# A change to a kernel

A Trainium2 kernel in Tile. Each change is traced through the code before it is run; then its result is given, and at the end why.

## The inputs

From the reference program:

~~~python
D_MODEL = 1024
BATCH = 1
SEQ = 512
DEPTH = 1
N_MIXERS = 4
QBLOCK = 128
NORM_EPS = 1e-6
NEG_BIG = -1e30
F32 = jnp.float32
DA_HEADS = 8
DA_HEAD_DIM = 64
DA_IN_WIDTH = 3 * DA_HEADS * 2 * DA_HEAD_DIM
NSA_HEADS = 16
NSA_KV_GROUPS = 2
NSA_HEAD_DIM = 64
NSA_QBLOCK = 64
CMP_BLOCK = 32
CMP_STRIDE = 16
CMP_HIDDEN = 256
SEL_BLOCK = 64
N_SELECT = 8
WINDOW = 512
NSA_IN_WIDTH = NSA_HEADS * NSA_HEAD_DIM + 6 * NSA_KV_GROUPS * NSA_HEAD_DIM + 3 * NSA_HEADS
GDN_HEADS = 8
GDN_HEAD_DIM = 128
GDN_CHUNK = 64
GDN_IN_WIDTH = 4 * GDN_HEADS * GDN_HEAD_DIM + 2 * GDN_HEADS
CONV_WIDTH = 4
LRU_WIDTH = D_MODEL
LRU_BLOCKS = 4
LRU_C = 8.0
N_GROUPS = 4
EXPERTS_PER_GROUP = 4
N_EXPERTS = N_GROUPS * EXPERTS_PER_GROUP
TOP_K_IN_GROUP = 2
D_EXPERT = 512
CTX_LEN = 256
GRID_W = 64
F_WIDTH = D_MODEL // 2
F_GROUPS = 4
F_GROUP_DIM = F_WIDTH // F_GROUPS
HEAD_DIM = 64
NA_WIDTH = D_MODEL - F_WIDTH
NA_HEADS = NA_WIDTH // HEAD_DIM
MIX_WIDTH = F_WIDTH + NA_WIDTH
WIN_ROWS_MAX = 8
def setup_inputs(seed=0):
    out = dict(first_inputs(seed))
    for name, value in second_inputs(seed + 1).items():
        if name != "x":
            out[name + "_2"] = value
    return out
def setup_inputs(seed=0):
    import zlib
    import numpy as np
    out = dict(_drawn_inputs(seed))
    spreads = {}
    factors = {'norm_ffn': 2.993,
     'da_q_norm': 4.668,
     'da_k_norm': 3.983,
     'da_lambda_q1': 2.874,
     'da_lambda_k2': 7.724,
     'da_subln': 3.412,
     'moe_b_group': 4.564,
     'moe_b_router': 8.0,
     'ctx_2': 2.855,
     'norm_g_2': 7.559,
     'b_ada_2': 3.702,
     'q_norm_g_2': 8.0,
     'k_norm_g_2': 8.0,
     'rel_bias_2': 40.174}
    for name, (base, spread) in spreads.items():
        noise = np.random.default_rng([zlib.crc32(name.encode()), seed]).standard_normal(out[name].shape)
        drawn = base * np.exp(spread * noise) if base else spread * noise
        out[name] = jnp.asarray(drawn.astype(out[name].dtype))
    for name, factor in factors.items():
        out[name] = (out[name] * factor).astype(out[name].dtype)
    return out
~~~

## The kernel

This version passes the check below. Parts that the changes do not touch are left out, as marked.

~~~python
import math
from contextlib import ExitStack
import numpy as np
import concourse.bass as bass
import concourse.tile as tile
from concourse import mybir
from concourse._compat import with_exitstack
F16 = mybir.dt.float16
F32 = mybir.dt.float32
I32 = mybir.dt.int32
AF = mybir.ActivationFunctionType
ALU = mybir.AluOpType
AX = mybir.AxisListType
PSUM = bass.MemoryType.PSUM
DRAM = bass.MemoryType.DRAM
P = 128
T = 512
D = 1024
NT = 4
KD = 8
EPS = 1e-6
NEG = -1e30
SW = 256.0
NE = 16
CAP = 96
NHALF = 257
def _table(items):
    t, n = {}, 0
    for name, w in items:
        t[name] = (n, n + w)
        n += w
    return t, n
COLS, NSMALL = _table((("qg", 1), ("kg", 1), ("subln", 1), ("q2g", 1), ("k2g", 1), ("g2", 8), ("cx", 8), ("cc", 8),
                       ("bada", 24), ("lam", 256), ("rb", 20), ("wr", 160), ("gffn", 8)))
CC, NCST = _table((("ident", 128), ("tri", 128), ("iota", CAP), ("g16", NE), ("e96", NE), ("sel", 2),
# ... lines 36 to 39 left out
    def put(name, a):
        c[:, CC[name][0]:CC[name][1]] = np.broadcast_to(np.asarray(a, np.float32), (P, CC[name][1] - CC[name][0]))
# ... lines 42 to 76 left out
def _window(rel):
    q = np.arange(P)
    k = np.arange(256)
    dr = k[None, :] % 8 - q[:, None] % 8 + 7
    dc = np.clip(k[None, :] // 8 - 8 - q[:, None] // 8, -15, 15) + 15
    return rel[:, dr, dc].transpose(1, 0, 2).reshape(P, 8 * 256)
@with_exitstack
def block_kernel(ctx: ExitStack, tc: tile.TileContext, a, out, dbg=None):
    nc = tc.nc
    const = ctx.enter_context(tc.tile_pool(name="const", bufs=1))
    big = ctx.enter_context(tc.tile_pool(name="big", bufs=1))
    wk = ctx.enter_context(tc.tile_pool(name="wk", bufs=1))
    tiny = ctx.enter_context(tc.tile_pool(name="tiny", bufs=3))
    psm = ctx.enter_context(tc.tile_pool(name="psm", bufs=3, space=PSUM))
    pst = ctx.enter_context(tc.tile_pool(name="pst", bufs=2, space=PSUM))
    pss = ctx.enter_context(tc.tile_pool(name="pss", bufs=3, space=PSUM))
    dram = ctx.enter_context(tc.tile_pool(name="dram", bufs=1, space=DRAM))
    def bank(kind, name):
        return {"mm": psm, "tp": pst, "sc": pss}[kind].tile([P, 512], F32, tag=kind, name=name)
    def slot(name):
        return big.tile([P, 4096], F32, tag="slot", bufs=9, name=name)
    def xslot(name):
        return slot(name)
    def w4(name, dt=F32):
        t = wk.tile([P, D], F32, tag="w4", bufs=5, name=name)
        return t if dt == F32 else t.bitcast(dt)
    def w2(name):
        return wk.tile([P, 512], F32, tag="w2", bufs=6, name=name)
    def sqt(name):
        return wk.tile([P, 512], F32, tag="sq", bufs=2, name=name)
    def h15(name):
        return wk.tile([P, 768], F16, tag="h15", bufs=5, name=name)
    def mm(o, lhsT, rhs, start, stop):
        nc.tensor.matmul(o, lhsT=lhsT, rhs=rhs, start=start, stop=stop)
    def mm3(o, lh, ll, rh, rl, first, last):
        mm(o, lh, rh, first, False)
        mm(o, lh, rl, False, False)
        mm(o, ll, rh, False, last)
    def stt(o, in0, sc, in1, op0=ALU.mult, op1=ALU.add):
        return nc.vector.scalar_tensor_tensor(o, in0, sc, in1, op0=op0, op1=op1)
    def hilo(h, l, src, scale=1.0):
        nc.scalar.activation(h, src, AF.Copy, scale=scale)
        if isinstance(scale, float) and scale == 1.0:
            return nc.vector.tensor_tensor(l, src, h, op=ALU.subtract)
        return stt(l, src, scale, h, op1=ALU.subtract)
    x_in = xslot("x_in").rearrange("p (t d) -> p t d", t=NT)
    cst = const.tile([P, NCST], F32, name="cst")
    gmixB = w4("gmixB")
    sm = const.tile([P, NSMALL], F32, name="sm")
    def S(name, i=0, n=1):
        lo = COLS[name][0]
        return sm[:, lo + i:lo + i + n]
    def K(name, i=0, n=None):
        lo, hi = CC[name]
        return cst[:, lo + i:(hi if n is None else lo + i + n)]
    ident = K("ident")
    mhalf = const.tile([P, 8], F32, name="mhalf")
    nc.gpsimd.memset(mhalf, -0.5)
    def load(src, name, width=4096, parts=1, q=None, between=()):
        t = slot(name)
        v = t[:, :width].rearrange("p (k n) -> p k n", k=src.shape[1])
        n = src.shape[1] // parts
        for i in range(parts):
            (q or nc.sync).dma_start(v[:, i * n:(i + 1) * n], src[:, i * n:(i + 1) * n])
            if i < len(between):
                between[i]()
        return t
    def cols(w, c):
        return w[:, c * 512:(c + 1) * 512].rearrange("(k p) n -> p k n", p=P)
    def rsqrt(ss, n, mult, eps, name):
        u = tiny.tile([P, n], F32, tag=f"rs{n}", name=name + "u")
        nc.vector.tensor_scalar(u, ss, mult, eps, op0=ALU.mult, op1=ALU.add)
        r = tiny.tile([P, n], F32, tag=f"rr{n}", name=name + "r")
        nc.gpsimd.tensor_tensor(r, u, mhalf[:, :n], op=ALU.pow)
        return r
    def row_rstd(src, name):
        ss = tiny.tile([P, 1], F32, tag="ss", name=name + "ss")
        junk = sqt(name + "j").bitcast(F16)
        nc.scalar.activation(junk, src, AF.Square, accum_out=ss)
        return rsqrt(ss, 1, 1.0 / D, EPS, name)
    def transpose_to(o, in_, n=P):
        nc.tensor.transpose(o, in_, ident[:n, :n])
    def flip_half(src, h, l, t, nm, scale, g):
        pt = bank("tp", f"{nm}{t}{g}")
        for k in range(4):
            transpose_to(pt[:, k * P:(k + 1) * P], src[:, (g * 4 + k) * P:(g * 4 + k + 1) * P])
        o = (slice(None), slice(g * 4, g * 4 + 4), slice(t * P, (t + 1) * P))
        hilo(h[o], l[o], pt.rearrange("p (k t) -> p k t", k=4), scale)
    def flip_rows(src, h, l, t, nm, scale):
        for g in range(2):
            flip_half(src, h, l, t, nm, scale, g)
    class Fill:
        def __init__(self, gen, total):
            self.gen, self.total, self.done, self.live = gen, total, 0, True
        def step(self, n=1):
            for _ in range(n):
                if self.live:
                    try:
                        next(self.gen)
                        self.done += 1
                    except StopIteration:
                        self.live = False
        def upto(self, frac):
            while self.live and self.done < frac * self.total:
                self.step()
        def drain(self):
            while self.live:
                self.step()
    def run_all(*gens):
        for g in gens:
            for _ in g:
                pass
    class Weights:
        def __init__(self, src, name, scale=SW, parts=1, pieces=4, width=4096, dst=None, q=None, between=(), pool=()):
            self.pool = pool
            self.r = load(src, name, width, parts, q, between)
            self.s = dst
            self.name, self.scale, self.pieces, self.width, self.i = name, scale, pieces, width, 0
        def piece(self, n=1):
            for _ in range(n):
# ... lines 197 to 202 left out
                h, l, r = self.s[:, 0, c], self.s[:, 1, c], self.r[:, c]
                if self.i in self.pool:
                    nc.scalar.activation(r, r, AF.Copy, scale=self.scale)
                    nc.scalar.activation(h, r, AF.Copy)
                    nc.gpsimd.tensor_tensor(l, r, h, op=ALU.subtract)
                else:
                    hilo(h, l, r, self.scale)
                self.i += 1
        @property
        def w(self):
            self.piece(self.pieces)
            v = self.s.rearrange("p v (k n) -> p v k n", n=512)
            return v[:, 0], v[:, 1]
    DQ = 1.0 / (64.0 * SW)
    def heads_norm(ps, o, name, desc):
        sq = sqt(name + "sq")
        nc.scalar.activation(sq, ps, AF.Square)
        ss = tiny.tile([P, 8], F32, tag="ss8", name=name + "ss8")
        nc.vector.reduce_sum(ss, sq.rearrange("p (h d) -> p h d", d=64), axis=AX.X)
        r = rsqrt(ss, 8, 1.0 / 64, EPS / (desc * desc), name)
        return lambda: nc.vector.tensor_tensor(o.rearrange("p (h d) -> p h d", d=64), ps.rearrange("p (h d) -> p h d", d=64),
                                               r[:, :, None].to_broadcast([P, 8, 64]), op=ALU.mult)
    def pairs_T(nats, gain, th, tl, name):
        n = len(nats) * P
        for j in range(4):
            pt = bank("tp", f"{name}p{j}")
            for t, nat in enumerate(nats):
                transpose_to(pt[:, t * P:(t + 1) * P], nat[:, j * P:(j + 1) * P])
            hilo(th[:, j, :n], tl[:, j, :n], pt[:, :n], gain(j))
            yield
    def project(ah, al, t, w, name, kk=range(KD), every=KD, dense=False, then=()):
        ps = bank("sc" if dense and (t + dense) % 2 == 0 else "mm", name)
        s = slice(t * P, (t + 1) * P)
        for i, k in enumerate(kk):
            mm3(ps, ah[:, k, s], al[:, k, s], w[0][:, k, :], w[1][:, k, :], k == kk[0], k == kk[-1])
            if i % every == every - 1 and k != kk[-1]:
                yield
                while then:
                    then.pop()()
        return ps
    def proj_heads(ah, al, n, w, gain, th, tl, desc, nm, nxt, every, late, done=None, dense=False, pop=1):
        nats = []
        scale = []
        for t in range(n):
            if t % 2 == 0:
                pair = w4(f"{nm}nat{t}")
            nat = pair[:, (t % 2) * 512:(t % 2) * 512 + 512]
            ps = done[t] if done else (yield from project(ah, al, t, w.w, f"{nm}{t}", every=every, dense=dense, then=scale))
            while scale:
                scale.pop()()
# ... lines 253 to 261 left out
    def proj_plain(ah, al, n, w, evac, nm, nxt, every, late, dense=False):
        for t in range(n):
            ps = yield from project(ah, al, t, w.w, f"{nm}{t}", every=every, dense=dense)
            if t == 0 and late:
                yield from late.pop()
            evac(t, ps)
            if nxt:
                nxt.piece(-(-4 // n))
            yield
    hT = slot("hT").bitcast(F16).rearrange("p (v k t) -> p v k t", v=2, k=KD)
    hTh, hTl = hT[:, 0], hT[:, 1]
    W = {}
    start = ExitStack()
    start.enter_context(tc.manual_schedule())
    def load_x(t):
        nc.sync.dma_start(x_in[:, t, :], a["x"][t * P:(t + 1) * P, :])
# ... lines 278 to 280 left out
    load_x(1)
    W["q0"] = Weights(cols(a["da_w_in"], 0), "wq0", parts=4, between=[lambda: load_x(2), lambda: load_x(3)])
    nc.sync.dma_start(sm, a["small"])
    W["k0"] = Weights(cols(a["da_w_in"], 2), "wk0")
    q0ps = {}
    def x_scale(t):
        rs0[t] = row_rstd(x_in[:, t, :], f"n{t}")
    def x_norm(t):
        stt(x_in[:, t, :], x_in[:, t, :], rs0[t], gmixB, op1=ALU.mult)
    def x_flip(t, g):
        flip_half(x_in[:, t, :], hTh, hTl, t, "hp", 64.0, g)
    def q0_part(t, p):
        if p == 0:
            q0ps[t] = bank("sc" if t == 3 else "mm", f"q0{t}")
        w = W["q0"].s.rearrange("p v (k n) -> p v k n", n=512)
        ts = slice(t * P, (t + 1) * P)
        for k in (2 * p, 2 * p + 1):
            mm3(q0ps[t], hTh[:, k, ts], hTl[:, k, ts], w[:, 0, k, :], w[:, 1, k, :], k == 0, k == KD - 1)
    def x_half(t):
        x_flip(t, 0)
        x_flip(t, 1)
# ... lines 302 to 330 left out
    lp = const.tile([P, 2], F32, name="lp")
# ... lines 332 to 335 left out
    csil = const.tile([P, KD, 32], F32, name="csil")
# ... lines 337 to 339 left out
    le = const.tile([P, 2], F32, name="le")
    nc.scalar.activation(le, lp, AF.Exp)
    lam = const.tile([P, 1], F32, name="lam")
    lt = const.tile([P, 1], F32, name="lt")
    nc.vector.tensor_sub(lt, le[:, 0:1], le[:, 1:2])
    nc.vector.tensor_scalar(lam, lt, 0.2, -1.0, op0=ALU.add, op1=ALU.mult)
    gq = const.tile([P, 8], F32, name="gq")
    gk = const.tile([P, 8], F32, name="gk")
    nc.vector.tensor_scalar(gq, K("gqs"), S("qg"), None, op0=ALU.mult)
    nc.vector.tensor_scalar(gk, K("gks"), S("kg"), None, op0=ALU.mult)
    g2 = const.tile([P, 2], F32, name="g2s")
    nc.vector.tensor_scalar_mul(g2, S("q2g", 0, 2), 16.0)
    wog = const.tile([P, 1], F32, name="wog")
    nc.vector.tensor_scalar_mul(wog, S("subln"), 0.8 * SW)
    tri = const.tile([P, P], F16, name="tri")
    nc.vector.tensor_copy(tri, K("tri"))
    ones = const.tile([P, P], F16, name="ones")
    nc.gpsimd.memset(ones, 1.0)
    misc = const.tile([P, 1152], F32, tag="misc", name="misc_a")
# ... lines 359 to 364 left out
    QK = [None, None]
    def proj_qkv(hf, every, nxt):
        late = []
        qk = QK[hf]
        vh, vl = vx[:, hf, 0], vx[:, hf, 1]
        W[f"v{hf}"] = Weights(cols(a["da_w_in"], 4 + hf), f"wv{hf}")
        yield from proj_heads(hTh, hTl, NT, W[f"q{hf}"], lambda j: gq[:, hf * 4 + j:hf * 4 + j + 1], qk[:, 0], qk[:, 1], DQ,
                              f"q{hf}", W[f"k{hf}"], every, late, None if hf else q0ps, not hf)
        if hf == 0:
            W["q1"] = Weights(cols(a["da_w_in"], 1), "wq1")
        yield from proj_heads(hTh, hTl, NT, W[f"k{hf}"], lambda j: gk[:, hf * 4 + j:hf * 4 + j + 1], qk[:, 2], qk[:, 3], DQ,
                              f"k{hf}", W[f"v{hf}"], every, late, None, 0 if hf else 2)
        if hf == 0:
            W["k1"] = Weights(cols(a["da_w_in"], 3), "wk1")
        def evac(t, ps):
            hilo(vh[:, t, :], vl[:, t, :], ps, 1.0 / SW)
        yield from proj_plain(hTh, hTl, NT, W[f"v{hf}"], evac, f"v{hf}", nxt, every, late, not hf)
    def qkslot(hf):
        QK[hf] = slot(f"qk{hf}").bitcast(F16).rearrange("p (v j t) -> p v j t", v=4, j=4)
    def attention(hf, fill, last=None):
# ... lines 385 to 390 left out
        def scores(h, i):
            n = P * (i + 1)
            nm = f"{hf * 4 + h}{i}"
            pscs = [bank("sc", f"s{nm}{c}") for c in range(2)]
            for step in range(3):
                for c in range(2):
                    r = slice(c * 64, c * 64 + 64)
                    A = (qh, qh, ql)[step]
                    B = (kh, kl, kh)[step]
                    mm(pscs[c][:, :n], A[r, h, i * P:(i + 1) * P], B[r, h, :n], step == 0, step == 2)
            st[h, i] = pscs
        def soft1(h, i):
# ... lines 403 to 406 left out
            if i == 0:
                sums_h[h] = tiny.tile([P, 2, 4], F32, tag="sums", name="sums" + nm)
            sums = sums_h[h]
            pex = []
            for c, ps in enumerate(st[h, i]):
                z = w2(f"z{nm}{c}")
                mx = tiny.tile([P, 1], F32, tag="mx", name=f"mx{nm}{c}")
                nc.vector.tensor_tensor_reduce(out=z[:, :n], in0=ps[:, :n], in1=master[:, 384 - P * i:],
                                               scale=1.0, scalar=-3e38, op0=ALU.add, op1=ALU.max, accum_out=mx)
                nmx = tiny.tile([P, 1], F32, tag="nmx", name=f"nmx{nm}{c}")
# ... lines 417 to 420 left out
        def soft2(h, i):
            n = P * (i + 1)
            nm = f"{hf * 4 + h}{i}"
            pex, sums = st[h, i], sums_h[h]
            rho = tiny.tile([P, 1], F32, tag="rho", name="rho" + nm)
            nc.vector.reciprocal(rho, sums[:, 1, i:i + 1])
            nc.vector.tensor_scalar(rho, rho, sums[:, 0, i:i + 1], lam, op0=ALU.mult, op1=ALU.mult)
            stt(pex[0][:, :n], pex[1][:, :n], rho, pex[0][:, :n])
            st[h, i] = pex[0]
        def flip(h, i):
            n = P * (i + 1)
            nm = f"{hf * 4 + h}{i}"
            pd = st[h, i]
            pt = bank("tp", "pt" + nm)
            for b in range(i + 1):
                transpose_to(pt[:, b * P:(b + 1) * P], pd[:, b * P:(b + 1) * P])
            pth, ptl = h15("pth" + nm), h15("ptl" + nm)
            hilo(pth[:, :n], ptl[:, :n], pt[:, :n], 256.0)
            st[h, i] = (pth, ptl)
        def values(h, i):
            if i == 0:
                pos[h] = bank("mm", f"o{hf * 4 + h}")
            pth, ptl = st.pop((h, i))
            hs = slice(h * P, (h + 1) * P)
            for b in range(i + 1):
                bs = slice(b * P, (b + 1) * P)
                mm3(pos[h][:, i * P:(i + 1) * P], pth[:, bs], ptl[:, bs], vh[:, b, hs], vl[:, b, hs], b == 0, b == i)
        def norm_o(h):
            head = hf * 4 + h
            po = pos[h]
            sq = sqt(f"osq{head}")
            nc.scalar.activation(sq, po, AF.Square)
            ss = tiny.tile([P, 4], F32, tag="oss", name=f"oss{head}")
            nc.vector.reduce_sum(ss, sq.rearrange("p (h d) -> p h d", d=P), axis=AX.X)
            ep = tiny.tile([P, 4], F32, tag="oep", name=f"oep{head}")
            s0 = sums_h[h][:, 0, :]
            stt(ep, s0, EPS * 128.0 * 16384.0 ** 2, s0, op1=ALU.mult)
            nc.vector.tensor_tensor(ss, ss, ep, op=ALU.add)
            r = rsqrt(ss, 4, 65536.0 / (128.0 * 16384.0 ** 2), 0.0, f"or{head}")
            pos[h] = (po, r)
        def scale_o(h):
            head = hf * 4 + h
            po, r = pos[h]
            on = w2(f"on{head}")
            nc.vector.tensor_tensor(on.rearrange("p (h d) -> p h d", d=P), po.rearrange("p (h d) -> p h d", d=P),
                                    r[:, :, None].to_broadcast([P, 4, P]), op=ALU.mult)
            pos[h] = on
        def flip_o(h):
            head = hf * 4 + h
            on = pos.pop(h)
            pt = bank("tp", f"ot{head}")
            for i in range(NT):
                transpose_to(pt[:, i * P:(i + 1) * P], on[:, i * P:(i + 1) * P])
            hilo(oTh[:, head, :].rearrange("p (c r) -> p c r", r=8), oTl[:, head, :].rearrange("p (c r) -> p c r", r=8),
                 pt.rearrange("p (r c) -> p c r", r=8))
        n = len(steps)
        for s in range(n + 4):
            if s < n:
                scores(*steps[s])
            fill.upto((s + 0.4) / (n + 1))
            if s < n:
                soft1(*steps[s])
            if 1 <= s <= n:
                flip(*steps[s - 1])
            if s >= 2 and (s - 2) % 4 == 3 and s - 2 < n:
                norm_o(steps[s - 2][0])
            fill.upto((s + 0.8) / (n + 1))
            if s < n:
                soft2(*steps[s])
            if s >= 3 and (s - 3) % 4 == 3 and s - 3 < n:
                scale_o(steps[s - 3][0])
            if 1 <= s <= n:
                values(*steps[s - 1])
            if last and s > n:
                last(s - n - 1)
            if s >= 4 and (s - 4) % 4 == 3 and s - 4 < n:
                flip_o(steps[s - 4][0])
        fill.drain()
    mod = const.tile([P, 24, 2], F32, name="mod")
    aff = const.tile([P, 2, KD], F32, name="aff")
    def modulation(n):
        r = load(cols(a["w_ada"], n), f"ada{n}").rearrange("p (k n) -> p k n", k=KD)
        yield
        ps = bank("sc", f"adap{n}")
        for k in range(KD):
            j = k % 4
            mm(ps[32 * j:32 * j + 32, :], csil[:, k, :], r[:, k, :], k < 4, k >= 4)
        yield
        ar = sqt(f"ar{n}")
        nc.scalar.activation(ar, ps, AF.Copy)
        yield
        mp = bank("sc", f"modp{n}")
        for q in range(4):
            mm(mp[:, q * 2:q * 2 + 2], ar[:, q * P:(q + 1) * P], K("sel"), True, True)
        nc.vector.tensor_tensor(mod[:, n * 4:n * 4 + 4, :], mp[:, :8].rearrange("p (n v) -> p n v", v=2),
                                S("bada", n * 4, 4)[:, :, None].to_broadcast([P, 4, 2]), op=ALU.add)
        yield
    def modulated():
        ada = {n: modulation(n) for n in range(6)}
        order = (2, 3, 0, 1, 4, 5)
        for n in order[:2]:
            next(ada[n])
        for i in range(6):
            yield from ada[order[i]]
            if i + 2 < 6:
                next(ada[order[i + 2]])
            if i == 3:
                for v in range(2):
                    stt(aff[:, v, :], mod[:, 8:16, v], 1.0, S("g2", 0, 8), op0=ALU.add, op1=ALU.mult)
    qkslot(0)
    side = Fill(modulated(), 18)
    for i, _ in enumerate(proj_qkv(0, 2, None)):
        side.upto((i - 8) / 36)
    side.drain()
    qkslot(1)
    oT = slot("oT").bitcast(F16).rearrange("p (v k t) -> p v k t", v=2, k=KD)
    oTh, oTl = oT[:, 0], oT[:, 1]
    W["q1"].piece(4)
    attention(0, Fill(proj_qkv(1, 2, None), 56))
    D2 = 1.0 / (16.0 * SW)
    ws = []
    XP = slot("XP").rearrange("p (t d) -> p t d", t=NT)
    yps = {}
    def out_part(t, c, half, kk):
        if kk[0] == 0:
            yps[t, c] = bank("sc" if half and c else "mm", f"y{half}{t}{c}")
        s = slice(t * P, (t + 1) * P)
        wh, wl = (v.rearrange("p (k c) n -> p k c n", c=2) for v in ws[half].w)
        for k in kk:
            mm3(yps[t, c], oTh[:, half * 4 + k, s], oTl[:, half * 4 + k, s], wh[:, k, c, :], wl[:, k, c, :], k == 0, k == 3)
    def out_add(t, c):
        cs = slice(c * 512, (c + 1) * 512)
        stt(XP[:, t, cs], yps[t, c], 1.0 / (64.0 * SW), XP[:, t, cs])
    def out_rows(t, c, half):
        out_part(t, c, half, [0, 1])
        if half == 0:
            yield
        out_part(t, c, half, [2, 3])
        out_add(t, c)
        yield
    def spread(col, o, nm):
        for c in range(2):
            ps = bank("mm", f"{nm}{c}")
            for q in range(4):
                mm(ps[:, q * P:(q + 1) * P], col(c * 4 + q).to_broadcast([P, P]), ident, True, True)
            nc.scalar.activation(o[:, c * 512:(c + 1) * 512], ps, AF.Copy)
            yield
    def wout(i):
        return Weights(a["da_w_out"][i * 512:(i + 1) * 512].rearrange("(k p) n -> p k n", p=P), f"wo{i}", wog, pool=range(4) if i else ())
    EW = []
    POOLED = {(0, 0): range(4), (0, 1): range(4), (0, 2): range(4)}
    def ahead(limit, q=None):
        while len(EW) < 3 * NE and sum(w.i < w.pieces for w in EW) < limit:
            e, j = divmod(len(EW), 3)
            nm = ("w_gate", "w_up", "w_down")[j]
            EW.append(Weights(a[nm][e].rearrange("(k p) n -> p k n", p=P), f"{nm}{e}", dst=sdown if j == 2 and e < NE - 2 else None, q=q, pool=POOLED.get((e, j), ())))
    def behind():
        xp = a["x"].rearrange("(r c) d -> c r d", r=8)
        for t in range(NT):
            nc.sync.dma_start(XP[:, t, :], xp[16 * t:16 * t + 16])
        ws.append(wout(1))
        for i in range(8):
            yield from out_rows(i // 2, i % 2, 0)
            if i >= 4:
                ws[1].piece(1)
    ws.append(wout(0))
    ws[0].piece(4)
    sdown = slot("sdown").bitcast(F16).rearrange("p (v n) -> p v n", v=2)
    def split(i, n=1):
        for i in range(i, i + n):
            EW[i // 4].piece()
    def early(i):
        if i == 0:
            ahead(3)
        split((0, 2, 4)[i], (2, 2, 1)[i])
        if i < 2:
            out_part(i, 0, 1, [0, 1, 2])
            out_part(i, 1, 1, [0, 1, 2])
    attention(1, Fill(behind(), 16), early)
    gainB = w4("gainB")
    nc.gpsimd.dma_start(gainB, a["norm_ffn"].partition_broadcast(P))
    nc.gpsimd.tensor_scalar(gainB, gainB, 64.0, None, op0=ALU.mult)
    XSh = const.tile([P, NT * D], F16, tag="late", name="XSh").rearrange("p (t d) -> p t d", t=NT)
    XS = [[XSh[:, t, :], w2(f"XSl{t}").bitcast(F16)] for t in range(NT)]
    y_d = dram.tile([NE * CAP, D], F32, name="y_d")
    lgp = bank("mm", "lgp")
    xTs = {}
    rs = {}
    def row_norm(t):
        rs[t] = row_rstd(XP[:, t, :], f"m{t}")
    def scaled_rows(t):
        xs = w4(f"xs{t}")
        stt(xs, XP[:, t, :], rs[t], gainB, op1=ALU.mult)
        nc.scalar.activation(XS[t][0], xs, AF.Copy)
        nc.gpsimd.tensor_tensor(XS[t][1], xs, XS[t][0], op=ALU.subtract)
    def flip_x(t, g):
        if g == 0:
            xTs[t] = w4(f"xT{t}").rearrange("p (k t) -> p k t", k=KD)
        pt = bank("tp", f"xTp{t}{g}")
        for k in range(4):
            transpose_to(pt[:, k * P:(k + 1) * P], XP[:, t, (g * 4 + k) * P:(g * 4 + k + 1) * P])
        o, i = xTs[t][:, g * 4:g * 4 + 4, :], pt.rearrange("p (k t) -> p k t", k=4)
        if g == 0:
            nc.scalar.activation(o, i, AF.Copy)
        else:
            nc.vector.tensor_copy(o, i)
    lgq = {}
    def last_logits():
        lgq[0] = bank("tp", "lgq")
        return lgq[0][:, :20]
    def logits(t):
        o = lgp[:, t * 20:(t + 1) * 20] if t < NT - 1 else last_logits()
        for k in range(KD):
            mm(o, xTs[t][:, k, :], wrg[:, k, :], k == 0, k == KD - 1)
    route = ExitStack()
    route.enter_context(tc.manual_schedule())
    def out_rest(t, c):
        out_part(t, c, 1, [3] if t < 2 else range(4))
        out_add(t, c)
    for t in range(NT - 1):
        split((5, 6, 7)[t], (1, 0, 1)[t])
        out_rest(t, 0)
        if t > 0:
            flip_x(t - 1, 0)
            flip_x(t - 1, 1)
        split((6, 9, 8)[t], (0, 0, 1)[t])
        out_rest(t, 1)
        row_norm(t)
        if t > 0:
            scaled_rows(t - 1)
            logits(t - 1)
        split(6, t == 1)
        ahead(3 if t < 2 else 4)
    if dbg == "x1":
        out_rest(3, 0)
        out_rest(3, 1)
        for t in range(NT):
            nc.sync.dma_start(out[t * P:(t + 1) * P, :], XP[:, t, :])
        return
    mk = const.tile([P, 1152], F32, tag="misc", name="misc_m")
    off = [0]
    def t3(shape, dt=F32):
        n = int(np.prod(shape))
        v = mk[:, off[0]:off[0] + n]
        off[0] += n
        if dt != F32:
            v = v.bitcast(dt)[:, :n]
        if len(shape) > 1:
            names = "abcd"[:len(shape)]
            v = v.rearrange(f"p ({' '.join(names)}) -> p {' '.join(names)}", **{c: s for c, s in zip(names, shape)})
        return v
    lg = t3([4, 20])
    def biased(t):
        stt(lg[:, t, :], lgp[:, t * 20:(t + 1) * 20] if t < NT - 1 else lgq[0][:, :20], rs[t], S("rb", 0, 20))
    out_rest(3, 0)
    flip_x(2, 0)
    flip_x(2, 1)
    scaled_rows(2)
    for t in range(2):
        biased(t)
    out_rest(3, 1)
    row_norm(3)
    logits(2)
    flip_x(3, 0)
    flip_x(3, 1)
    scaled_rows(3)
    biased(2)
    logits(3)
    biased(3)
    ahead(5)
    def first_max(v, n, oh, op=ALU.is_equal):
        m = t3([4])
        nc.vector.reduce_max(m, v, axis=AX.X)
        nc.vector.tensor_tensor(oh, v, m[:, :, None].to_broadcast([P, 4, n]), op=ALU.is_ge)
        stt(oh, oh, -64.0, K("g16", 0, n)[:, None, :].to_broadcast([P, 4, n]))
        i = t3([4])
        nc.vector.tensor_reduce(i, oh, axis=AX.X, op=ALU.min)
        nc.vector.tensor_tensor(oh, oh, i[:, :, None].to_broadcast([P, 4, n]), op=op)
        return m, oh
    lgg = lg[:, :, 0:4]
    mg, ohg = first_max(lgg, 4, t3([4, 4]), ALU.not_equal)
    les = t3([4, NE])
    stt(les.rearrange("p t (g e) -> p t g e", g=4), ohg[:, :, :, None].to_broadcast([P, 4, 4, 4]), NEG,
        lg[:, :, 4:20].rearrange("p t (g e) -> p t g e", g=4))
    OH = t3([2, 4, NE])
    m1, o1 = first_max(les, NE, OH[:, 0])
    les2 = t3([4, NE])
    stt(les2, o1, 4.0 * NEG, les)
    m2, o2 = first_max(les2, NE, OH[:, 1])
    A16 = t3([4, NE], F16)
    nc.vector.tensor_tensor(A16, o1, o2, op=ALU.add)
    pk = bank("sc", "pk")
    for t in range(NT):
        o = pk[:, t * NE:(t + 1) * NE]
        mm(o, tri, A16[:, t, :], True, t == 0)
        for u in range(t):
            mm(o, ones, A16[:, u, :], False, u == t - 1)
    for t in range(NT):
        mm(pk[:, 64:64 + NE], ones, A16[:, t, :], t == 0, t == NT - 1)
    rkp = pk[:, :64].rearrange("p (t e) -> p t e", t=4)
    rkm = t3([4, NE])
    stt(rkm, A16, -4096.0, rkp)
    SE = {}
    def chosen(se, rank):
        nc.vector.tensor_tensor(se, rank.to_broadcast([P, 4, CAP]), K("iota")[:, None, :].to_broadcast([P, 4, CAP]),
                                op=ALU.is_equal)
    def slots_of(e):
        SE[e] = h15(f"se{e}")[:, :4 * CAP].rearrange("p (t c) -> p t c", t=4)
        chosen(SE[e], rkm[:, :, e:e + 1])
    def picked(pt, se, g):
        for k in range(4):
            ds_ = slice((g * 4 + k) * P, (g * 4 + k + 1) * P)
            for t in range(NT):
                for v in range(2):
                    mm(pt[:, k * CAP:(k + 1) * CAP], XS[t][v][:, ds_], se[:, t, :], t + v == 0, t + v == NT)
    DG = 1.0 / (64.0 * SW)
    HS = 16.0
    W4 = 4 * CAP
    xgs, ht, psg = {}, {}, {}
    def pick(e):
        h, l = h15(f"xgh{e}"), h15(f"xgl{e}")
        for g in range(2):
            pt = bank("tp", f"xgp{e}{g}")
            picked(pt, SE[e], g)
            last = hilo(h[:, g * W4:(g + 1) * W4], l[:, g * W4:(g + 1) * W4], pt[:, :W4])
        xgs[e] = [v.rearrange("p (k t) -> p k t", k=KD) for v in (h, l)]
        return last
    def hidden(e, j, nxt):
        wh, wl = EW[3 * e + j].w
        h, l = xgs[e]
        ps = bank("mm", f"gu{j}_{e}")
        for m in range(4):
            ms = slice(m * P, (m + 1) * P)
            o = ps[:, m * CAP:(m + 1) * CAP]
            for k in range(KD):
                mm(o, wh[:, k, ms], h[:, k, :], k == 0, False)
                mm(o, wh[:, k, ms], l[:, k, :], False, False)
                mm(o, wl[:, k, ms], h[:, k, :], False, k == KD - 1)
            if nxt:
                nxt.piece()
        psg[e, j] = ps
    def silu(e):
        sg = w2(f"sg{e}")
        nc.scalar.activation(sg[:, :W4], psg[e, 0][:, :W4], AF.Silu, scale=DG)
        ht[e] = sg
    def gated(e):
        sg = ht[e]
        stt(sg[:, :W4], psg[e, 1][:, :W4], DG * HS, sg[:, :W4], op1=ALU.mult)
        hx = h15(f"hx{e}")
        hilo(hx[:, :W4], hx[:, W4:], sg[:, :W4])
        ht[e] = hx
    def down(e, nxt):
        hh, hl = ht[e][:, :W4], ht[e][:, W4:]
        wh, wl = (v.rearrange("p (f c) n -> p f c n", c=2) for v in EW[3 * e + 2].w)
        y = w4(f"y{e}")
        for c in range(2):
            ps = bank("sc", f"yp{e}{c}")
            for f in range(4):
                fs = slice(f * CAP, (f + 1) * CAP)
                mm3(ps[:CAP, :], hh[:, fs], hl[:, fs], wh[:, f, c, :], wl[:, f, c, :], f == 0, f == 3)
            if nxt:
                nxt.piece(2)
            cs = slice(c * 512, (c + 1) * 512)
            nc.scalar.activation(y[:CAP, cs], ps[:CAP, :], AF.Copy, scale=1.0 / (HS * SW))
        nc.gpsimd.dma_start(y_d[e * CAP:(e + 1) * CAP, :], y[:CAP, :])
    slots_of(0)
    split(9, 2)
    routed = pick(0)
    route.close()
    rest = ExitStack()
    rest.enter_context(tc.issue_after(routed.ins))
    EW[2].piece(4)
    slots_of(1)
    ex = t3([4, 4])
    nc.vector.tensor_tensor(ex, lgg, mg[:, :, None].to_broadcast([P, 4, 4]), op=ALU.subtract)
    nc.scalar.activation(ex, ex, AF.Exp)
    gate = t3([4])
    nc.vector.reduce_sum(gate, ex, axis=AX.X)
    nc.vector.reciprocal(gate, gate)
    wt = t3([2, 4])
    dl = t3([4])
    nc.vector.tensor_sub(dl, m2, m1)
    nc.scalar.activation(dl, dl, AF.Exp)
    den = t3([4])
    nc.vector.tensor_scalar(den, dl, 1.0, None, op0=ALU.add)
    nc.vector.reciprocal(den, den)
    nc.vector.tensor_tensor(wt[:, 0, :], den, gate, op=ALU.mult)
    nc.vector.tensor_tensor(wt[:, 1, :], wt[:, 0, :], dl, op=ALU.mult)
    rk = t3([4, NE])
    nc.vector.tensor_copy(rk, rkp)
    flag = t3([1], I32)
    nc.vector.tensor_reduce(flag, pk[:, 64:64 + NE], axis=AX.X, op=ALU.max)
    rsel = t3([2, 4])
    esel = t3([2, 4])
    pp = t3([2, 4, NE])
    nc.vector.tensor_tensor(pp, OH, rk[:, None].to_broadcast([P, 2, 4, NE]), op=ALU.mult)
    nc.vector.reduce_sum(rsel, pp, axis=AX.X)
    pe = pp.rearrange("p j t e -> p (j t) e")
    nc.vector.tensor_tensor(pe, OH.rearrange("p j t e -> p (j t) e"), K("e96")[:, None, :].to_broadcast([P, 8, NE]), op=ALU.mult)
    nc.vector.reduce_sum(esel, pp, axis=AX.X)
    posi = t3([2, 4], I32)
    stt(posi, rsel, CAP - 1.0, esel, op0=ALU.min)
    wmain = t3([2, 4])
    stt(wmain, rsel, float(CAP), wt, op0=ALU.is_lt, op1=ALU.mult)
    rest.close()
    for e in range(NE - 2):
        hidden(e, 0, EW[3 * e + 1])
        ahead(4)
        silu(e)
        slots_of(e + 2)
        pick(e + 1)
        nxt = EW[3 * e + 3]
        if e > 0:
            down(e - 1, nxt)
        else:
            nxt.piece(4)
        ahead(4)
        hidden(e, 1, EW[3 * e + 2])
        ahead(4)
        gated(e)
    tail = ExitStack()
    tail.enter_context(tc.manual_schedule())
    e = NE - 2
    hidden(e, 0, EW[3 * e + 1])
    silu(e)
    ahead(4)
    pick(e + 1)
    EW[3 * e + 2].piece(4)
    down(e - 1, None)
    hidden(e, 1, EW[3 * e + 3])
    cx = slot("ctx")
    crow = [cx[:, t * D:(t + 1) * D] for t in range(2)]
    AB = [cx[:, t * D:(t + 1) * D] for t in range(2, 4)]
    for t in range(2):
        nc.sync.dma_start(crow[t], a["ctx"][t * P:(t + 1) * P, :])
    gated(e)
    e = NE - 1
    hidden(e, 0, EW[3 * e + 1])
    silu(e)
    W["k"] = Weights(cols(a["w_in"], 3), "bk")
    down(e - 1, EW[3 * e + 2])
    W["v"] = Weights(cols(a["w_in"], 4), "bv")
    crs = [row_rstd(crow[t], f"cn{t}") for t in range(2)]
    for t in range(2):
        nc.vector.tensor_scalar(crow[t], crow[t], crs[t], None, op0=ALU.mult)
    hidden(e, 1, None)
    W["k"].piece(1)
    gated(e)
    run_all(spread(lambda k: aff[:, 0, k:k + 1], AB[0], "aB"))
    run_all(spread(lambda k: mod[:, k, 0:1], AB[1], "bB"))
    most = nc.values_load(flag[0:1, 0:1], min_val=0, max_val=2 * T)
    with tc.If(most > CAP):
        rj, w16, tmp = t3([4, NE]), t3([4, NE]), t3([4, NE])
        nc.vector.tensor_copy(rj, rkm)
        for j in range(2):
            nc.vector.tensor_tensor(w16 if j == 0 else tmp, OH[:, j], wt[:, j, :, None].to_broadcast([P, 4, NE]), op=ALU.mult)
        nc.vector.tensor_tensor(w16, w16, tmp, op=ALU.add)
        y2_d = dram.tile([CAP, D], F32, name="y2_d")
        rr, rw, ri = t3([4]), t3([4]), t3([4], I32)
        with tc.For_i(1, (T + CAP - 1) // CAP, 1):
            nc.vector.tensor_scalar(rj, rj, -float(CAP), None, op0=ALU.add)
            with tc.For_i(0, NE, 1) as e:
                se = h15("xse")[:, :W4].rearrange("p (t c) -> p t c", t=4)
                chosen(se, rj[:, :, 0:1])
                xgT = w4("xxgT")[:, :KD * CAP].rearrange("p (k t) -> p k t", k=KD)
                for g in range(2):
                    pt = bank("tp", f"xxgp{g}")
                    picked(pt, se, g)
                    nc.vector.tensor_scalar(xgT[:, g * 4:g * 4 + 4, :].rearrange("p k t -> p (k t)"), pt[:, :W4], 1.0 / 64.0,
                                            None, op0=ALU.mult)
                pgu = []
                for j, nm in enumerate(("w_gate", "w_up")):
                    r = slot("x" + nm).rearrange("p (k n) -> p k n", k=KD)
                    nc.sync.dma_start(r, a[nm][bass.ds(e, 1)].rearrange("o (k p) n -> p (o k) n", p=P))
                    ps = bank("mm", f"xgu{j}")
                    for m in range(4):
                        for k in range(KD):
                            mm(ps[:, m * CAP:(m + 1) * CAP], r[:, k, m * P:(m + 1) * P], xgT[:, k, :], k == 0, k == KD - 1)
                    pgu.append(ps)
                sg = w2("xsg")
                nc.scalar.activation(sg[:, :W4], pgu[0][:, :W4], AF.Silu)
                nc.vector.tensor_tensor(sg[:, :W4], pgu[1][:, :W4], sg[:, :W4], op=ALU.mult)
                r = slot("xw_down").rearrange("p (k n) -> p k n", k=4)
                nc.sync.dma_start(r, a["w_down"][bass.ds(e, 1)].rearrange("o (k p) n -> p (o k) n", p=P))
                y = w4("xy")
                for c in range(2):
                    ps = bank("sc", f"xyp{c}")
                    cs = slice(c * 512, (c + 1) * 512)
                    for f in range(4):
                        mm(ps[:CAP, :], sg[:, f * CAP:(f + 1) * CAP], r[:, f, cs], f == 0, f == 3)
                    nc.vector.tensor_copy(y[:CAP, cs], ps[:CAP, :])
                nc.sync.dma_start(y2_d[:, :], y[:CAP, :])
                nc.vector.tensor_scalar(rr, rj[:, :, 0], 4096.0, None, op0=ALU.add)
                nc.vector.tensor_scalar(ri, rr, 0.0, CAP - 1.0, op0=ALU.max, op1=ALU.min)
                stt(rw, rr, 0.0, w16[:, :, 0], op0=ALU.is_ge, op1=ALU.mult)
                stt(rw, rr, float(CAP), rw, op0=ALU.is_lt, op1=ALU.mult)
                for t in range(NT):
# ... lines 918 to 926 left out
    def fetch(t):
        for j in range(2):
            nc.gpsimd.indirect_dma_start(out=yg[j][:, t, :], out_offset=None, in_=y_d[:, :],
                                         in_offset=bass.IndirectOffsetOnAxis(ap=posi[:, j, t:t + 1], axis=0))
    def combined(t):
        for j in range(2):
            stt(XP[:, t, :], yg[j][:, t, :], wmain[:, j, t:t + 1], XP[:, t, :])
# ... lines 934 to 941 left out
    cnT = const.tile([P, 4096], F16, tag="late", name="cnT")
    cnh, cnl = (cnT[:, i * 2048:(i + 1) * 2048].rearrange("p (k t) -> p k t", k=KD) for i in range(2))
    def context_cols(k):
        pt = bank("tp", f"cnp{k}")
        for t in range(2):
            transpose_to(pt[:, t * P:(t + 1) * P], crow[t][:, k * P:(k + 1) * P])
        u = sqt(f"cnu{k}")[:, :256]
        nc.scalar.activation(u, pt[:, :256], AF.Identity, scale=aff[:, 1, k:k + 1], bias=mod[:, k, 1:2])
        hilo(cnh[:, k, :], cnl[:, k, :], u, 16.0)
# ... lines 951 to 958 left out
    def row_scale(t):
        rr[t] = row_rstd(XP[:, t, :], f"xn{t}")
    def row_affine(t):
        x = w4(f"xr{t}")
        stt(x, XP[:, t, :], rr[t], AB[0], op1=ALU.mult)
        nc.gpsimd.tensor_tensor(x, x, AB[1], op=ALU.add)
        xr[t] = x
    def row_flip(t):
        flip_rows(xr[t], xh, xl, t, "xnp", 16.0)
    def evac_vc(t, ps):
        hilo(vch[:, t, :], vcl[:, t, :], ps, 1.0 / SW)
    late = []
    cps = {}
    def project_c(nm, t, kk=range(KD)):
        if kk[0] == 0:
            cps[nm, t] = bank("sc" if nm == "vc" else "mm", f"{nm}{t}")
        w = W[nm[0]].w
        s = slice(t * P, (t + 1) * P)
        for k in kk:
            mm3(cps[nm, t], cnh[:, k, s], cnl[:, k, s], w[0][:, k, :], w[1][:, k, :], k == 0, k == KD - 1)
    def load_bias(j):
        nb = lc[:, 1024:1536]
        nc.gpsimd.dma_start(nb, a["nbias"][:, j * 512:(j + 1) * 512])
        nc.gpsimd.tensor_scalar(nb, nb, 2048.0, None, op0=ALU.mult)
# ... lines 983 to 1010 left out
    row_scale(3)
    W["q"] = Weights(cols(a["w_in"], 2), "bq", q=nc.scalar)
    row_affine(2)
    row_flip(1)
# ... lines 1015 to 1021 left out
    maskb = const.tile([P, 1152], F32, tag="misc", name="misc_b")
    mask = maskb[:, :768]
    nc.sync.dma_start(mask, a["mask"])
    lc = const.tile([P, 2048], F32, tag="late", name="late_b")
# ... lines 1026 to 1037 left out
    xw = [xw[:, v] for v in range(2)]
    W["ng"] = Weights(cols(a["w_in"], 5), "ngw")
    ngv = slot("ngv")
    ng = ngv[:, :2048].rearrange("p (t n) -> p t n", t=NT)
    vx16 = ngv[:, 2048:].bitcast(F16).rearrange("p (v t n) -> p v t n", v=2, t=NT)
    vxh, vxl = vx16[:, 0], vx16[:, 1]
    for i, b in enumerate((1, 2, 3, 0)):
        ps = bank("sc" if i % 2 else "mm", f"vx{b}")
        vw = W["v"].w
        for k in range(KD):
            bh, bl = (v[:, k, :] for v in xw) if b == 0 else (v[:, k, 128 * b - 64:128 * b + 64] for v in (xh, xl))
            mm3(ps, bh, bl, vw[0][:, k, :], vw[1][:, k, :], k == 0, k == KD - 1)
        if i == 0:
            run_all(late.pop())
        hilo(vxh[:, b, :], vxl[:, b, :], ps, 1.0 / SW)
        W["q"].piece()
    W["f"] = Weights(cols(a["w_in"], 0), "bf")
    run_all(proj_heads(xh, xl, NT, W["q"], lambda j: g2[:, 0:1], qxh, qxl, D2, "qx", W["ng"], KD, late, None, True))
    for t in range(NT):
        s = slice(t * P, (t + 1) * P)
        ps = bank("sc" if t % 2 else "mm", f"ng{t}")
        gw = W["ng"].w
        for k in range(KD):
# ... lines 1061 to 1069 left out
    SC = 1.0 / 65536.0
    def fourier():
# ... lines 1072 to 1079 left out
        def first(g):
            fh, fl = fold[g]
            ps = bank("mm", f"ab{g}")
            for s in range(2):
                for q in range(2):
                    cs = slice(q * 256 + s * P, q * 256 + (s + 1) * P)
                    ds_ = slice(q * P, (q + 1) * P)
                    mm3(ps[:, s * 256 + q * P:s * 256 + (q + 1) * P], fh[:, cs], fl[:, cs], dfg[:, 0, ds_], dfg[:, 1, ds_],
                        True, True)
            nyp = bank("tp", f"nyp{g}")
            mm3(nyp[0:1, :P], fh[:, 512:513], fl[:, 512:513], dfg[:, 0, :P], dfg[:, 1, :P], True, True)
            yield
# ... lines 1092 to 1094 left out
        for g in range(4):
# ... lines 1096 to 1117 left out
            yield
        W["fg"] = Weights(cols(a["w_in"], 1), "fgw")
        yield from first(3)
        cw = slot("dfts").bitcast(F16).rearrange("p (v n) -> p v n", v=2)
# ... lines 1122 to 1125 left out
        nys = const.tile([1, 257], F16, name="nys")
        nc.vector.tensor_scalar(nys, nyq, 1024.0, None, op0=ALU.mult)
        for g in range(4):
# ... lines 1129 to 1148 left out
            yield
        f4 = Weights(a["w_four"].rearrange("(k p) n -> p k n", p=P), "wfour", width=2048)
        fos = {}
        def fouriered(t):
# ... lines 1153 to 1159 left out
            yield
            pt = bank("tp", f"fT{t}")
            for k in range(4):
                transpose_to(pt[:, k * P:(k + 1) * P], fg[:, 512 + k * P:512 + (k + 1) * P])
            hilo(cTh[:, 0:4, s], cTl[:, 0:4, s], pt.rearrange("p (k t) -> p k t", k=4), 4.0)
        for t in range(NT):
# ... lines 1166 to 1169 left out
            if t == NT - 1:
                W["o0"] = Weights(cols(a["w_out"], 0), "bo0")
            yield
            if t > 0:
# ... lines 1174 to 1177 left out
    ISC = 1.0 / 2048.0
    KEYS = [[(0, 448, 64), (64, 0, 192)], [(0, 64, 256)], [(0, 192, 256)], [(0, 320, 192), (192, 0, 64)]]
    VB = [[0, 1], [1, 2], [2, 3], [3, 0]]
    def neighbours(fill):
        steps = [(j, t) for j in range(4) for t in range(NT)]
        st, pos = {}, {}
        def scores(j, t):
            pscs = [bank("sc", f"ns{t}{j}{c}") for c in range(2)]
            for (o, s0, n), (bh, bl) in [(x, (kxh, kxl)) for x in KEYS[t]] + [((256, 0, 256), (kch, kcl))]:
                for step in range(3):
                    for c in range(2):
                        r = slice(c * 64, c * 64 + 64)
                        A = (qxh, qxh, qxl)[step]
                        B = (bh, bl, bh)[step]
                        mm(pscs[c][:, o:o + n], A[r, j, t * P:(t + 1) * P], B[r, j, s0:s0 + n], step == 0, step == 2)
            st[j, t] = pscs
        def soft(j, t):
            if t == 0:
# ... lines 1196 to 1198 left out
                pos[j, "s"] = tiny.tile([P, 8], F32, tag="nsum", name=f"nsum{j}")
            sums = pos[j, "s"]
            zs = []
            for c in range(2):
# ... lines 1203 to 1208 left out
                mx = tiny.tile([P, 1], F32, tag="mx", name="mx" + nm)
                nc.vector.tensor_tensor_reduce(out=z, in0=st[j, t][c], in1=m, scale=1.0, scalar=-3e38, op0=ALU.add,
                                               op1=ALU.max, accum_out=mx)
                nmx = tiny.tile([P, 1], F32, tag="nmx", name="nmx" + nm)
# ... lines 1213 to 1216 left out
        def flip(j, t):
            ps = []
            for c in range(2):
                z = st[j, t][c]
                nm = f"n{j}{t}{c}"
                pt = bank("tp", "pt" + nm)
                for b in range(4):
                    transpose_to(pt[:, b * P:(b + 1) * P], z[:, b * P:(b + 1) * P])
                pth, ptl = h15("pth" + nm), h15("ptl" + nm)
                hilo(pth[:, :512], ptl[:, :512], pt, 256.0)
                ps.append((pth, ptl))
            st[j, t] = ps
        def values(j, t):
            if t == 0:
                pos[j] = bank("mm", f"na{j}")
            for c in range(2):
                pth, ptl = st[j, t][c]
                hs = slice((2 * j + c) * 64, (2 * j + c + 1) * 64)
                os_ = slice((2 * t + c) * 64, (2 * t + c + 1) * 64)
                for b in range(4):
                    bs = slice(b * P, (b + 1) * P)
                    vh, vl, vb = (vxh, vxl, VB[t][b]) if b < 2 else (vch, vcl, b - 2)
                    mm3(pos[j][:, os_], pth[:, bs], ptl[:, bs], vh[:, vb, hs], vl[:, vb, hs], b == 0, b == 3)
        def gated_o(j):
            rc = tiny.tile([P, 8], F32, tag="nrc", name=f"nrc{j}")
            nc.vector.reciprocal(rc, pos[j, "s"])
            nc.vector.tensor_scalar(rc, rc, 1.0 / 4096.0, None, op0=ALU.mult)
            on = sqt(f"non{j}")
            nc.vector.tensor_tensor(on.rearrange("p (h d) -> p h d", d=64), pos[j].rearrange("p (h d) -> p h d", d=64),
                                    rc[:, :, None].to_broadcast([P, 8, 64]), op=ALU.mult)
            nc.vector.tensor_tensor(on.rearrange("p (t d) -> p t d", t=4), on.rearrange("p (t d) -> p t d", t=4),
                                    ng[:, :, j * P:(j + 1) * P], op=ALU.mult)
            pos[j] = on
        def flip_o(j):
            pt = bank("tp", f"nT{j}")
            for t in range(NT):
                transpose_to(pt[:, t * P:(t + 1) * P], pos[j][:, t * P:(t + 1) * P])
            hilo(cTh[:, 4 + j, :], cTl[:, 4 + j, :], pt, 4.0)
# ... lines 1255 to 1273 left out
    gxc = const.tile([P, KD], F32, name="gxc")
    nc.vector.tensor_scalar(gxc, mod[:, 16:24, 0], 1.0 / (4.0 * SW), None, op0=ALU.mult)
    run_all(spread(lambda k: gxc[:, k:k + 1], gB, "gB"))
    W["o1"] = Weights(cols(a["w_out"], 1), "bo1")
    ow = [W["o0"].w, W["o1"].w]
    op = out.rearrange("(r c) d -> c r d", r=8)
# ... lines 1280 to 1290 left out
def host_arrays(i):
# ... lines 1292 to 1294 left out
    parts = {
        "qg": np.tile(f("da_q_norm")[0], 2)[:, None],
        "kg": np.tile(f("da_k_norm")[0], 2)[:, None],
        "subln": f("da_subln")[0][:, None],
        "q2g": np.tile(f("q_norm_g_2")[0], 2)[:, None],
        "k2g": np.tile(f("k_norm_g_2")[0], 2)[:, None],
# ... lines 1301 to 1309 left out
    return {
        "x": f("x")[0], "small": np.concatenate([parts[n] for n in COLS], 1), **_consts(),
        "da_w_in": f("da_w_in")[0], "da_w_out": f("da_w_out")[0], "norm_mix": f("norm_mix")[0], "norm_ffn": f("norm_ffn")[0],
        "w_gate": f("moe_w_gate")[0], "w_up": f("moe_w_up")[0], "w_down": f("moe_w_down")[0],
        "w_ada": f("w_ada_2")[0], "w_in": f("w_in_2")[0], "w_four": f("w_four_2")[0], "w_out": f("w_out_2")[0],
        "ctx": f("ctx_2")[0], "nbias": _window(f("rel_bias_2")[0]),
    }
def kernel(**inputs):
# ... lines 1318 to 1322 left out
    for n, v in arrays.items():
        aps[n[3:]] = nc.dram_tensor(n, v.shape, mybir.dt.from_np(v.dtype), kind="ExternalInput").ap()
    out = nc.dram_tensor("out", (T, D), F32, kind="ExternalOutput").ap()
# ... lines 1326 to 1330 left out
~~~

## The check

Each version is built for the chip and then run in the instruction-level simulator with its race detector on. The run must end, and the outputs must be finite and agree with the reference within bounds. A version can fail by a data race, a semaphore race, a deadlock, NaN or inf, wrong values, a read of memory that it has not written, or a refusal by the build. The simulator fills memory that was never written with NaN and refuses most reads of bytes that still belong to an earlier tile. Tile gives a tile its slot at its first write; tiles of one tag take their slots in the order in which the code first writes them, while other ready work may be reordered; a deadlock over slots is found when the kernel is built. The race detector takes semaphore waits and drains, with what follows from them, as order. Queue order serves between TensorE's matmuls and transposes, except in the row-tile case below; on another engine it does not order a compute instruction's write after an earlier compute instruction's read, whatever the distance. It also counts as data races, when nothing orders them, two engines on one PSUM bank and 32-partition quadrant, reads included; two matmuls from different row tiles of one tiling mode into one bank and quadrant; and two Pool instructions in which different Q7 cores both read or both write the same 16 partitions, the cores being counted from each operand's start partition. A wait on an engine's compute instruction covers its earlier compute instructions. Most reads of SBUF or PSUM bytes last written under another tensor's name are refused, padding included.

## Change 1, to the kernel above

~~~diff
--- before.py
+++ after.py
@@ -566,7 +566,7 @@
             nc.scalar.activation(o[:, c * 512:(c + 1) * 512], ps, AF.Copy)
             yield
     def wout(i):
-        return Weights(a["da_w_out"][i * 512:(i + 1) * 512].rearrange("(k p) n -> p k n", p=P), f"wo{i}", wog, pool=range(4) if i else ())
+        return Weights(a["da_w_out"][i * 512:(i + 1) * 512].rearrange("(k p) n -> p k n", p=P), f"wo{i}", wog)
     EW = []
     POOLED = {(0, 0): range(4), (0, 1): range(4), (0, 2): range(4)}
     def ahead(limit, q=None):
@@ -596,6 +596,8 @@
         if i < 2:
             out_part(i, 0, 1, [0, 1, 2])
             out_part(i, 1, 1, [0, 1, 2])
+        else:
+            out_part(2, 1, 1, [0, 1, 2])
     attention(1, Fill(behind(), 16), early)
     gainB = w4("gainB")
     nc.gpsimd.dma_start(gainB, a["norm_ffn"].partition_broadcast(P))
@@ -626,7 +628,7 @@
             nc.vector.tensor_copy(o, i)
     lgq = {}
     def last_logits():
-        lgq[0] = bank("tp", "lgq")
+        lgq[0] = bank("sc", "lgq")
         return lgq[0][:, :20]
     def logits(t):
         o = lgp[:, t * 20:(t + 1) * 20] if t < NT - 1 else last_logits()
@@ -635,28 +637,43 @@
     route = ExitStack()
     route.enter_context(tc.manual_schedule())
     def out_rest(t, c):
-        out_part(t, c, 1, [3] if t < 2 else range(4))
+        out_part(t, c, 1, [3] if t < 2 or (t, c) == (2, 1) else range(4))
         out_add(t, c)
-    for t in range(NT - 1):
-        split((5, 6, 7)[t], (1, 0, 1)[t])
-        out_rest(t, 0)
-        if t > 0:
-            flip_x(t - 1, 0)
-            flip_x(t - 1, 1)
-        split((6, 9, 8)[t], (0, 0, 1)[t])
-        out_rest(t, 1)
-        row_norm(t)
-        if t > 0:
-            scaled_rows(t - 1)
-            logits(t - 1)
-        split(6, t == 1)
-        ahead(3 if t < 2 else 4)
     if dbg == "x1":
-        out_rest(3, 0)
-        out_rest(3, 1)
         for t in range(NT):
+            out_rest(t, 0)
+            out_rest(t, 1)
             nc.sync.dma_start(out[t * P:(t + 1) * P, :], XP[:, t, :])
         return
+    out_rest(0, 0)
+    out_rest(0, 1)
+    row_norm(0)
+    out_rest(1, 0)
+    out_rest(1, 1)
+    out_rest(2, 1)
+    flip_x(0, 0)
+    flip_x(0, 1)
+    row_norm(1)
+    out_rest(2, 0)
+    scaled_rows(0)
+    logits(0)
+    flip_x(1, 0)
+    flip_x(1, 1)
+    row_norm(2)
+    out_rest(3, 0)
+    scaled_rows(1)
+    logits(1)
+    split(5)
+    flip_x(2, 0)
+    flip_x(2, 1)
+    out_rest(3, 1)
+    row_norm(3)
+    scaled_rows(2)
+    logits(2)
+    flip_x(3, 0)
+    flip_x(3, 1)
+    scaled_rows(3)
+    logits(3)
     mk = const.tile([P, 1152], F32, tag="misc", name="misc_m")
     off = [0]
     def t3(shape, dt=F32):
@@ -672,21 +689,9 @@
     lg = t3([4, 20])
     def biased(t):
         stt(lg[:, t, :], lgp[:, t * 20:(t + 1) * 20] if t < NT - 1 else lgq[0][:, :20], rs[t], S("rb", 0, 20))
-    out_rest(3, 0)
-    flip_x(2, 0)
-    flip_x(2, 1)
-    scaled_rows(2)
-    for t in range(2):
+    for t in range(NT):
         biased(t)
-    out_rest(3, 1)
-    row_norm(3)
-    logits(2)
-    flip_x(3, 0)
-    flip_x(3, 1)
-    scaled_rows(3)
-    biased(2)
-    logits(3)
-    biased(3)
+    split(6, 2)
     ahead(5)
     def first_max(v, n, oh, op=ALU.is_equal):
         m = t3([4])
@@ -784,7 +789,7 @@
             nc.scalar.activation(y[:CAP, cs], ps[:CAP, :], AF.Copy, scale=1.0 / (HS * SW))
         nc.gpsimd.dma_start(y_d[e * CAP:(e + 1) * CAP, :], y[:CAP, :])
     slots_of(0)
-    split(9, 2)
+    split(8, 3)
     routed = pick(0)
     route.close()
     rest = ExitStack()
~~~

### Trace

1. The hunks in order.
 - `wout`: drops `pool=`, so `wo1` is split by `hilo` on ScalarE and VectorE, with no Pool work.
 - `early(2)`: adds `out_part(2, 1, 1, [0, 1, 2])`, an "sc" bank opened early.
 - `last_logits`: `lgq` moves from tag "tp" to "sc".
 - `out_rest`: (2, 1) now adds only k = 3. The loop over t is unrolled in a new order, and the `dbg` branch is moved up.
 - `biased`: all four calls now follow `logits(3)`. `split(6, 2)` comes before `ahead(5)`, and the intermediate `ahead` calls are gone.
 - `split(9, 2)` becomes `split(8, 3)`.

2. `wout(1)`. Is the new split path legal with a tensor scale? `hilo` runs `activation(h, src, AF.Copy, scale=scale)`. `isinstance(scale, float)` is false for `wog`, so it goes on to `stt(l, src, scale, h, op1=ALU.subtract)`. `wo0` takes that same path, with `wog` a [P, 1] SBUF scalar written before its use. The result is scaled r minus h, as on the Pool path. The lines of `piece` that choose `self.s` are partly left out, but `pool` only selects the branch shown.

3. `early(2)`. With n = 16 it runs at s = 19, before `flip_o` of the last head in that same trip. It reads `oTh[:, 4 + k]` for k = 0, 1, 2, heads 4 to 6. Head 6 is flipped when s - 4 = 11, at s = 15, so those bytes are written. `ws[1]` needs four pieces: `behind` yields 16 times, and the `upto(17.4 / 17)` at s = 17 gives a target of 16.4, which drives the generator past its last `piece(1)`. In any case `.w` calls `piece(4)`. k = 3 is left for `out_rest(2, 1)`, whose `[3]` matches and ends with stop.

4. "sc" banks, three buffers. The first writes after the last scores are y1 01, y1 11, y1 21, then y1 31, `lgq`, `pk`.
 - The first three fill the pool.
 - y1 31 takes the buffer freed by `out_add(0, 1)`, `lgq` the one freed by `out_add(1, 1)`, and `pk` the one freed by `out_add(2, 1)`. All three adds stand earlier in the code.
 - No wait on a later instruction arises here, and each open group has a bank to itself.

5. "mm" banks, three buffers. y1 00 and y1 10 are open from `early`; `o7` is read last by `scale_o` at s = 18. y1 20 is next, then `lgp` at `logits(0)`, then y1 30. `out_add(0, 0)` and `out_add(1, 0)` precede `logits(0)`, and `out_add(2, 0)` precedes it as well. At most `lgp` and one y are then live. Each `logits(t)` is one closed run of eight matmuls, so a later start flag in `lgp` clears bits and not finished data, as the Trainium skill's PSUM page states. "tp" serves `flip_x`, whose evacuation follows each time.

6. "slot" and the weight pieces. The early pieces are 0 to 4. `split(5)`, `split(6, 2)` and `split(8, 3)` give 5, 6, 7, 8, 9, 10, the set of the old code. At `ahead(5)` EW0 and EW1 are finished and EW2 is not, so EW3 to EW6 are loaded: length 7, as before. The loads come after the last read of `oT` and of `wo1`, so their release does not depend on later code.

7. "w4", five buffers. First writes: `gainB`, xT0, xs0, xT1, xs1, xT2, xs2, xT3, xs3. xT2 can take the buffer of xT0, whose last reader is `logits(0)`, emitted earlier. xs2 can take that of xs0, whose last readers are in `scaled_rows(0)`. xT3 can take that of xT1, read last by `logits(1)`, also earlier. This rotation closes.

8. "tiny", three buffers per tag. `row_norm(t)` stores `rs[t] = row_rstd(...)`, and `rsqrt` returns `r = tiny.tile([P, n], F32, tag=f"rr{n}", ...)`. With n = 1 the tag is "rr1", in a pool opened with `bufs=3`. How many of these tiles must live at once? Each `rs[t]` is read by `scaled_rows(t)` and again by `biased(t)`, as the scalar in `stt(lg[:, t, :], ..., rs[t], S("rb", 0, 20))`.
 - `row_norm(0)`, `row_norm(1)` and `row_norm(2)` take all three buffers.
 - `row_norm(3)` is the fourth first write and needs the buffer of `rs[0]`.
 - `rs[0]` has a reader left, `biased(0)`, now inside `for t in range(NT): biased(t)` after `logits(3)`.

9. In the old order, `for t in range(2): biased(t)` stood before `out_rest(3, 1)` and `row_norm(3)`. So `rs[0]` and `rs[1]` were done with before the fourth tile was written. The removed loop carried that release with it.

10. Can the late `biased(0)` still slip ahead? Its data are ready once `logits(2)` ends: `lgp`, `rs[0]` and `mk`. But the section is under `tc.manual_schedule()`, entered on `route` and closed only after `pick(0)`, so VectorE should take its instructions in written order. On VectorE the order is: the tensor_scalar of `row_norm(3)`, xs2, ..., xs3 from `scaled_rows(3)`, and then `biased(0)`. xs3 reads `rs[3]`. The Pool `pow` that writes `rs[3]` waits for the buffer of `rs[0]`, and `biased(0)` can free it only after xs3. The chain closes: `biased(0)` waits behind xs3, xs3 on the `pow`, and the `pow` on `biased(0)`.

11. Pool adds a second knot: the `pow` of `row_norm(3)` stands ahead of the subtract of `scaled_rows(2)` on that queue, so XS[2] stalls too. The other per-row tags do not join in: "ss" and "rs1" are dead after each `rsqrt`, and `sqt` serves as junk.

12. The remaining places: `lg` in `mk` is still written before `first_max` reads it; `split(8, 3)` finishes pieces 8 to 10, and `EW[2].piece(4)` follows later; the `dbg` branch is not taken.

13. Weighing. The only fault met is four live "rr1" tiles in three buffers, with the release of the first placed after an instruction that needs the fourth. It does not depend on data or timing as long as the manual section keeps code order. The one doubt is a reordering that would lift `biased(0)` above xs3. The forecast is a deadlock over slots, found when the kernel is built.

Verdict before the run: it deadlocks (chance of passing: 6 in 100).

### Result

The version deadlocked.

~~~text
DeadlockException: Deadlock detected!
Tile m3r_3086 (needed by I-3087, InstTensorTensor from kernel.py::150) is waiting for a slot of tag 'rr1' of pool 'tiny' (bufs=3); all of that tag's slots are held by m0r_2945, m1r_2977, m2r_3023.
Tile sdown_2007 (needed by I-3264, InstActivation from kernel.py::206) is waiting for a slot of tag 'slot' of pool 'big' (bufs=9); all of that tag's slots are held by XP_1995, w_down0_2842, w_down1_3141, w_gate0s_2844, w_gate1_3137, w_gate2_3143, w_up0_2840, w_up0s_2899, w_up1_3139.
If the tiles on a line above must be live at the same time, raise bufs= for their tag or give some of them another tag.
  line 1331, in kernel: with tile.TileContext(nc) as tc:
~~~

## Why change 1 failed

Another version passed the same check. Against the failing version:

~~~diff
--- before.py
+++ after.py
@@ -645,6 +645,21 @@
             out_rest(t, 1)
             nc.sync.dma_start(out[t * P:(t + 1) * P, :], XP[:, t, :])
         return
+    mk = const.tile([P, 1152], F32, tag="misc", name="misc_m")
+    off = [0]
+    def t3(shape, dt=F32):
+        n = int(np.prod(shape))
+        v = mk[:, off[0]:off[0] + n]
+        off[0] += n
+        if dt != F32:
+            v = v.bitcast(dt)[:, :n]
+        if len(shape) > 1:
+            names = "abcd"[:len(shape)]
+            v = v.rearrange(f"p ({' '.join(names)}) -> p {' '.join(names)}", **{c: s for c, s in zip(names, shape)})
+        return v
+    lg = t3([4, 20])
+    def biased(t):
+        stt(lg[:, t, :], lgp[:, t * 20:(t + 1) * 20] if t < NT - 1 else lgq[0][:, :20], rs[t], S("rb", 0, 20))
     out_rest(0, 0)
     out_rest(0, 1)
     row_norm(0)
@@ -663,10 +678,12 @@
     out_rest(3, 0)
     scaled_rows(1)
     logits(1)
+    biased(0)
     split(5)
     flip_x(2, 0)
     flip_x(2, 1)
     out_rest(3, 1)
+    biased(1)
     row_norm(3)
     scaled_rows(2)
     logits(2)
@@ -674,23 +691,8 @@
     flip_x(3, 1)
     scaled_rows(3)
     logits(3)
-    mk = const.tile([P, 1152], F32, tag="misc", name="misc_m")
-    off = [0]
-    def t3(shape, dt=F32):
-        n = int(np.prod(shape))
-        v = mk[:, off[0]:off[0] + n]
-        off[0] += n
-        if dt != F32:
-            v = v.bitcast(dt)[:, :n]
-        if len(shape) > 1:
-            names = "abcd"[:len(shape)]
-            v = v.rearrange(f"p ({' '.join(names)}) -> p {' '.join(names)}", **{c: s for c, s in zip(names, shape)})
-        return v
-    lg = t3([4, 20])
-    def biased(t):
-        stt(lg[:, t, :], lgp[:, t * 20:(t + 1) * 20] if t < NT - 1 else lgq[0][:, :20], rs[t], S("rb", 0, 20))
-    for t in range(NT):
-        biased(t)
+    biased(2)
+    biased(3)
     split(6, 2)
     ahead(5)
     def first_max(v, n, oh, op=ALU.is_equal):
~~~

The first line of the message names tile `m3r_3086`, tag 'rr1', pool 'tiny' (bufs=3), with all slots held by `m0r_2945`, `m1r_2977` and `m2r_3023`. These are the `r` tiles that `rsqrt` allocates for `row_norm(0)` to `row_norm(3)`; I-3087 is an InstTensorTensor, which fits the `pow` that writes the fourth.

Each `rs[t]` has two readers, `scaled_rows(t)` and `biased(t)`. The change put every `biased` behind `logits(3)`, so the slot of `rs[0]` is freed only after `scaled_rows(3)`, which stands earlier on VectorE under `tc.manual_schedule()` and reads `rs[3]`. The fourth tile waits for `biased(0)`, and `biased(0)` stands behind a reader of the fourth tile. The rule on slots comes from the message and the stated check: three buffers, four live tiles.

The second line, `sdown_2007` on tag 'slot', is likely a consequence: its write, I-3264, comes later, and the repair touches no slot line.

The repair puts `biased(0)` after `logits(1)` and `biased(1)` before `row_norm(3)`, and moves `mk`, `t3`, `lg` and `biased` above them. This cures the cycle, because the first slot is released before the fourth tile's first write.

On a chip. The build stops while the instructions are being ordered, so no program exists and nothing reaches a chip.

The trace in hindsight. Steps 8 to 10 decided it: four "rr1" tiles in three buffers, with `biased(0)` behind xs3. The result settles the doubt that a reordering would lift `biased(0)`.

Step 11 is false in "the `pow` of `row_norm(3)` stands ahead of the subtract of `scaled_rows(2)` on that queue, so XS[2] stalls too" being "a second knot": `biased(0)` needs no XS tile, so that stall only follows from the first cycle.

Step 6 stands in "their release does not depend on later code": the message lists neither `oT` nor `wo1` among the holders of 'slot', and the loads of EW3 to EW6 hold theirs. It left `sdown` uncounted, whose first write now follows those loads.

The passing version shows no second fault.

To carry over. When the reads of a rotating tile are moved later under a manual schedule, count the tiles of its tag still unread at each new first write against `bufs`, and check that the read which frees the oldest slot does not stand behind an instruction that needs that write.
